# A change to a kernel

A Trainium2 kernel in raw Bass. Each change is traced through the code before it is run; then its result is given, and at the end why.

## The inputs

From the reference program:

~~~python
D_MODEL = 1024
BATCH = 1
SEQ = 1024
DEPTH = 2
F32 = jnp.float32
EPS = 1e-6
Q_BLOCK = 128
ROPE_THETA = 500000.0
ROT_FRACTION = 4
SSD_HEADS = 4
SSD_HEAD_DIM = 64
SSD_D_INNER = SSD_HEADS * SSD_HEAD_DIM
SSD_GROUPS = 2
SSD_STATE = 128
SSD_CONV = 4
SSD_CONV_DIM = SSD_D_INNER + 2 * SSD_GROUPS * SSD_STATE
SSD_CHUNK = 128
DSA_HEADS = 4
DSA_HEAD_DIM = 64
IDX_HEADS = 8
IDX_DIM = 64
IDX_TOPK_MAX = 256
MLA_HEADS = 4
MLA_Q_RANK = 256
MLA_KV_RANK = 128
MLA_NOPE = 64
MLA_ROPE = 32
MLA_V = 64
FOX_HEADS = 4
FOX_HEAD_DIM = 64
FOX_FORGET_BIAS_INIT = 2.0
MIX_WIDTH = SSD_D_INNER + DSA_HEADS * DSA_HEAD_DIM + MLA_HEADS * MLA_V + FOX_HEADS * FOX_HEAD_DIM
IN_COLS = sum(IN_SPLITS)
MOE_GROUPS = 4
MOE_EXPERTS_PER_GROUP = 8
MOE_EXPERTS = MOE_GROUPS * MOE_EXPERTS_PER_GROUP
MOE_TOPK = 2
MOE_FF = 256
MOE_BLOCK = 128
kernel_name = 'hybrid_ssd_dsa_mla_fox_hmoe'
~~~

The reference program's inputs, by name, type and shape:

~~~text
x: float32 [1, 1024, 1024]
positions: int32 [1, 1024]
norm_mix: float32 [2, 1024]
w_in: float32 [2, 1024, 3184]
ssd_conv_w: float32 [2, 4, 768]
ssd_conv_b: float32 [2, 768]
ssd_dt_bias: float32 [2, 4]
ssd_a_log: float32 [2, 4]
ssd_d: float32 [2, 4]
ssd_norm: float32 [2, 256]
mla_q_norm: float32 [2, 256]
mla_w_uq: float32 [2, 256, 384]
mla_kv_norm: float32 [2, 128]
mla_w_ukv: float32 [2, 128, 512]
fox_f_bias: float32 [2, 4]
w_out: float32 [2, 1024, 1024]
norm_ffn: float32 [2, 1024]
router_group_w: float32 [2, 1024, 4]
router_group_b: float32 [2, 4]
router_expert_w: float32 [2, 1024, 32]
router_expert_b: float32 [2, 32]
expert_w_gate: float32 [2, 32, 1024, 256]
expert_w_up: float32 [2, 32, 1024, 256]
expert_w_down: float32 [2, 32, 256, 1024]
final_norm: float32 [1024]
~~~

## The kernel

This version passes the check below. Parts that the changes do not touch are left out, as marked.

~~~python
from contextlib import ExitStack
import numpy as np
import concourse.bass as bass
from concourse import mybir
F32 = mybir.dt.float32
I32 = mybir.dt.int32
BF16 = mybir.dt.bfloat16
F16 = mybir.dt.float16
ALU = mybir.AluOpType
ACT = mybir.ActivationFunctionType
AX_X = mybir.AxisListType.X
P = 128
EPS = 1e-6
NEG = -1e30
DEPTH, SEQ, D = 2, 1024, 1024
T = SEQ // P
K = D // P
HALF = 512
NH, HD = 4, 64
# ... lines 20 to 25 left out
GROUPS, PER_GROUP, FF = 4, 8, 256
EXPERTS = GROUPS * PER_GROUP
N_ASSIGN = 2 * SEQ
OVER = N_ASSIGN // P - 1
NW = 4
QUADS = EXPERTS // NW
SINGLES = EXPERTS // 2
HALF_P = P // 2
QUAD_UNITS = 3
QUAD_SINGLES = QUAD_UNITS - 1
UNITS = QUADS * QUAD_UNITS
BLOCKS = UNITS + OVER
SLOT_ROWS = BLOCKS + 1
# ... lines 39 to 41 left out
class Ring:
    def __init__(self):
        self.n = 0
    def next(self):
        self.n += 1
        return self.n - 1
class Chain:
    def __init__(self, eng, sem):
        self.eng, self.sem, self.n = eng, sem, 0
# ... lines 51 to 56 left out
def trunk(nc, x_in, positions, norm_mix, w_in, conv_w, conv_b, dt_bias, a_log, ssd_d, ssd_norm,
# ... lines 58 to 61 left out
    with ctx:
        def sb(name, shape, dt=F32):
            return ctx.enter_context(nc.sbuf_tensor(name, shape, dt))
        X = sb("residual", [P, T, D])
        HT = sb("normed_cols", [P, K, SEQ])
        YT = sb("heads_cols", [P, K, SEQ])
        WR = sb("w_ring", [P, 2, K, HALF])
# ... lines 69 to 72 left out
        before = sb("before", [P, P], BF16)
# ... lines 74 to 99 left out
        def g(off, *shape, dt=F32, parts=P):
            n = int(np.prod(shape))
            v = G[0:parts, off:off + n]
            if dt is not F32:
                v = v.bitcast(dt)
            if len(shape) == 2:
                v = v.rearrange("p (a b) -> p a b", a=shape[0])
            if len(shape) == 3:
                v = v.rearrange("p (a b c) -> p a b c", a=shape[0], b=shape[1])
            return v
        PS = [ctx.enter_context(nc.psum_tensor(f"bank{i}", [P, 2 * HALF], F32)) for i in range(4)]
        def bank(i):
            return PS[i // 2][:, (i % 2) * HALF:(i % 2 + 1) * HALF]
        layer_sems = []
        def sem(name):
            s = ctx.enter_context(nc.semaphore(name))
            layer_sems.append(s)
            return s
# ... lines 118 to 124 left out
        first_w = ctx.enter_context(nc.semaphore("first_w"))
        setup_dma2 = ctx.enter_context(nc.semaphore("setup_dma2"))
# ... lines 127 to 140 left out
        tr_ready = sem("tr_ready")
        tr_taken = [sem("tr_taken_vec"), sem("tr_taken_act")]
# ... lines 143 to 151 left out
        v2p = sem("vec_to_pe")
        p2v = sem("pe_to_vec")
# ... lines 154 to 196 left out
        over_idx = sem("over_idx")
# ... lines 198 to 200 left out
        xg_in = [sem(f"xg_in{i}") for i in range(QUAD_UNITS)]
        gu_in = [sem(f"gu_in{i}") for i in range(NW)]
        dn_in = [sem(f"dn_in{i}") for i in range(NW)]
        x_turned_lo = sem("x_turned_lo")
        x_turned = sem("x_turned")
        x_lo = sem("x_lo")
        x_hi = sem("x_hi")
        gu_done = sem("gu_done")
        gate_done = sem("gate_done")
        act_done = sem("act_done")
        a_turned = sem("a_turned")
        a_taken = sem("a_taken")
        dn_done = sem("dn_done")
        y_lo = sem("y_lo")
# ... lines 215 to 221 stand in the diff
        def barrier(eng, k):
            eng.drain().then_inc(phase_done, 1)
            reached(eng, k)
        def settled(eng, s, value):
            eng.wait_ge(s, value)
            eng.sem_inc(wait_carrier, 1)
        def wait_later(eng, s, value):
            if not (isinstance(value, int) and value == 0):
                eng.wait_ge(s, value)
# ... lines 231 to 238 left out
        CHUNKS = [
# ... lines 240 to 248 left out
        SSD_CHUNKS, DSA_CHUNKS, LATER_CHUNKS = (0, 1, 2), (3, 4), (5, 6, 7)
# ... lines 250 to 309 left out
        at, junk_at = 8640, 10944
# ... lines 311 to 383 left out
        def stats(tile, h, n, field):
            at = NH * (tile % 2) + h
# ... lines 386 to 399 left out
        wts = g(16600, 2, T)
        dest_i = g(16616, 2, T, dt=I32)
        idx_i = g(16640, SLOT_ROWS, dt=I32)
        normed = g(4096, T, D)
        row_hot = g(12288, T * P, dt=F16).rearrange("p (k n t) -> p k n t", k=2, n=P)
        row_of_slot = g(13312, T * P // 2, dt=F16).rearrange("p (n t) -> p n t", n=P)
        blk_of_slot = g(13824, T * SLOT_ROWS // 2, dt=F16).rearrange("p (n t) -> p n t", n=SLOT_ROWS)
        blk_hot = g(14336, T * SLOT_ROWS, dt=F16).rearrange("p (k n t) -> p k n t", k=2, n=SLOT_ROWS)
        slot_at = g(15104, 2 * T, dt=F16).rearrange("p (a b) -> p a b", a=2)
# ... lines 409 to 417 left out
        key_col, rank_col, base_tmp, base_col, low_col = (g(15520 + i, 1, parts=EXPERTS) for i in range(5))
        base_diag, low_diag, at_rank = (g(15528 + 16 * i, EXPERTS // 2, dt=BF16, parts=EXPERTS) for i in range(3))
        order_i = g(16760, EXPERTS, dt=I32)
        ROUTED = ((0, 4), (4, 6), (6, T))
        WAIT_CHOICE, WAIT_ORDER, WAIT_TABLES, WAIT_ROWS = 14, 9, 24, 28
        Wgu = [buf.rearrange("p a b -> p (a b)").rearrange("p (g k n) -> p g k n", g=2, k=K)
               for buf in (WR[:, 0, :, :], WR[:, 1, :, :], HT[:, 0:4, :], HT[:, 4:8, :])]
        Wd = [YT[:, 2 * i:2 * i + 2, :] for i in range(NW)]
# ... lines 426 to 431 stand in the diff
        sg = g(13312, QUAD_UNITS, FF)
# ... lines 433 to 444 stand in the diff
                sp.dma_start(pos_i, positions.rearrange("b (t p) -> p (b t)", p=P)).then_inc(pos_in, 16)
            sp.dma_start(gain[:, :], norm_mix[0, :].unsqueeze(0).to_broadcast([P, D])).then_inc(gain_in, 16)
# ... lines 447 to 462 stand in the diff
                    if c >= 2:
                        sp.wait_ge(w_used, c - 1)
                    at = 0
                    spans = CHUNKS[c][0] if c < OUT_CHUNK else [((c - OUT_CHUNK) * HALF, (c - OUT_CHUNK + 1) * HALF)]
                    src = w_in if c < OUT_CHUNK else w_out
                    for a, b in spans:
                        sp.dma_start(WR[:, c % 2, :, at:at + b - a],
# ... lines 470 to 476 left out
                for i, v in enumerate((dt_bias, a_log, f_bias)):
                    sp.dma_start(head_par[:, i, :], v[l, :].unsqueeze(0).to_broadcast([P, NH])).then_inc(params_in, 16)
                sp.dma_start(dskip[:, :], ssd_d[l, :].unsqueeze(0).to_broadcast([P, NH])).then_inc(params_in, 16)
                sp.dma_start(rbias[:, 0:GROUPS], rg_b[l, :].unsqueeze(0).to_broadcast([P, GROUPS])).then_inc(params_in, 16)
                sp.dma_start(rbias[:, GROUPS:], re_b[l, :].unsqueeze(0).to_broadcast([P, EXPERTS])).then_inc(params_in, 16)
                for c in range(2, 7):
                    load_chunk(c)
                first = sum(1 for _ in uses(SSD_CHUNKS + DSA_CHUNKS))
                later = list(uses(LATER_CHUNKS))
                for i, (c, use, part, last_use) in enumerate(later):
                    width, name, hs = use[3] if use[0] == "row" else HALF, use[1], slice(part * HALF, (part + 1) * HALF)
                    sp.wait_ge(proj_taken, first + i + 1)
# ... lines 489 to 499 left out
                sp.wait_ge(proj_taken, first + len(later))
                sp.dma_start(HT[64:66, :, :].rearrange("p k (c n) -> p (k c) n", n=P),
                             ones[64:66, :].unsqueeze(1).to_broadcast([2, K * T, P])).then_inc(fox_fixed, 16)
                sp.dma_start(HT[0:HD, :, :], fox_qk_dram.rearrange("(h d) s -> d h s", d=HD)).then_inc(fox_in, 16)
# ... lines 504 to 516 left out
                for i in range(2):
                    sp.dma_start(fox_v[i].rearrange("p t h d -> p t (h d)"),
                                 fox_v_dram[i * HALF:(i + 1) * HALF, :].rearrange("(t p) n -> p t n", p=P)).then_inc(fox_in, 16)
                reached(sp, PHASE["fox"])
# ... lines 521 to 527 stand in the diff
                    sp.dma_start(h2_dram[t * P:(t + 1) * P, :], normed[:, t, :]).then_inc(h2_out, 16)
                sp.dma_start(gain[:, :], gains_dram[l + 1, :].unsqueeze(0).to_broadcast([P, D])).then_inc(gain_in, 16)
                sp.wait_ge(out_ready, 2 * T)
                def load_gu(e, s):
                    sp.dma_start(Wgu[s][:, 0, :, :], w_gate[l, e].rearrange("(p k) n -> p k n", k=K)).then_inc(gu_in[s], 16)
                    sp.dma_start(Wgu[s][:, 1, :, :], w_up[l, e].rearrange("(p k) n -> p k n", k=K)).then_inc(gu_in[s], 16)
                def load_dn(e, s):
                    sp.dma_start(Wd[s], w_down[l, e].rearrange("(p k) n -> p k n", k=2)).then_inc(dn_in[s], 16)
# ... lines 536 to 548 left out
                def store_y(u, block, s):
                    sp.wait_ge(y_lo, u + 1)
                    settled(sp, y_hi, u + 1)
                    sp.dma_start(ys_dram[bass.ds(block * P, P), :], yb[:, s, :]).then_inc(y_out[s], 16)
                with sp.Fori(0, QUADS - 1) as quad:
                    for i, ws in enumerate(UNIT_W):
                        u = quad * QUAD_UNITS + i
                        next_ranks = [quad * 2 + (2 + w) if i < QUAD_SINGLES else quad * 2 + (SINGLES + w) for w in ws]
                        which = [chosen_expert(rank) for rank in next_ranks]
                        settled(sp, gu_done, u + 1)
                        for w, e in zip(ws, which):
                            load_gu(e, w)
                        settled(sp, dn_done, u + 1)
# ... lines 562 to 567 stand in the diff
                with sp.Fori(0, OVER) as j:
                    with sp.If(n_over > j):
# ... lines 570 to 585 stand in the diff
                        sp.dma_start(out[0, t * P:(t + 1) * P, :], normed[:, t, :]).then_inc(out_stored, 16)
                layer_end(sp, l)
            sp.wait_ge(out_stored, 16 * T)
        @block.gpsimd
        def _(pool):
# ... lines 591 to 618 left out
            with pool.Fori(0, DEPTH) as l:
# ... lines 620 to 640 left out
                for u in range(UNITS):
                    s = u % QUAD_UNITS
                    at = unit_block(u // QUAD_UNITS, s)
                    if u >= QUAD_UNITS:
                        pool.wait_ge(x_turned, u - QUAD_UNITS + 1)
# ... lines 646 to 673 stand in the diff
        @block.tensor
        def _(pe):
            tr = Ring()
            def turn(pieces, wait=None):
                r = tr.next()
                if r >= 2:
                    pe.wait_ge(tr_taken[r % 2], r // 2)
                for col, rows, src in pieces:
                    last = pe.transpose(bank(4 + r % 2)[0:rows, col:col + src.shape[0]], src,
                                        ident[0:src.shape[0], 0:src.shape[0]])
                last.then_inc(tr_ready, 1)
                return r
            def use_product(out, c, use, part, steps=range(K)):
                kind, _, at, width = use
# ... lines 688 to 696 left out
            def turn_normed(first, then=lambda n: None):
                for t in range(T):
                    pe.wait_ge(rows_normed, first + t + 1)
# ... lines 700 to 707 left out
            def setup_use(n):
                if n == 0:
                    pe.wait_ge(first_w, 32)
# ... lines 711 to 713 left out
            with pe.Fori(0, DEPTH) as l:
                tr, proj, lg, och = Ring(), Ring(), Ring(), Ring()
# ... lines 716 to 732 left out
                def attend(*kinds, extra=None):
# ... lines 734 to 770 left out
                    def pair_values(both):
# ... lines 772 to 776 left out
                        for u in sorted({u for u, _, _ in both}):
                            for r in turned[u]:
                                pe.wait_ge(tr_taken[r % 2], r // 2 + 1)
                        for b in range(t + 1):
                            for i, (u, of_unit, h) in enumerate(both):
                                at = (of_unit * (t + 1) + b) * P
# ... lines 783 to 799 left out
                def forget_sums(t, h):
                    if (t, h) == (4, 0):
                        pe.wait_ge(fox_logs, 1)
                        r = tr.next()
                        pe.wait_ge(tr_taken[r % 2], r // 2)
# ... lines 805 to 810 left out
                        m.then_inc(tr_ready, 1)
# ... lines 812 to 842 left out
                def chunk_rows(c):
# ... lines 844 to 847 left out
                    for h in range(NH):
                        at = ssd_dd[c % 2][:, h * P:(h + 1) * P]
# ... lines 850 to 890 left out
                first = proj.n
# ... lines 892 to 956 left out
                pe.wait_ge(v2p, 3)
                turn_rows(lambda t, b: rowE[:, t, b * P:(b + 1) * P], 3)
                pe.wait_ge(tr_taken[(tr.n - 1) % 2], (tr.n - 1) // 2 + 1)
                pe.wait_ge(tr_taken[tr.n % 2], (tr.n - 2) // 2 + 1)
# ... lines 961 to 981 left out
                for c in range(2):
                    slot = (OUT_CHUNK + c) % 2
                    pe.wait_ge(w_loaded[slot], 16 * (sum(len(CHUNKS[x][0]) for x in range(2 + slot, OUT_CHUNK, 2)) + 1))
# ... lines 985 to 996 left out
                def route_tile(t):
                    if t == 0:
                        pe.wait_ge(router_w, 32)
                    for r in (tr.n - 2, tr.n - 1):
                        pe.wait_ge(tr_taken[r % 2], r // 2 + 1)
# ... lines 1002 to 1004 left out
                    if any(t == b - 1 for _, b in ROUTED):
                        m.then_inc(p2v, 1)
# ... lines 1007 to 1043 left out
                pe.wait_ge(v2p, 4)
                ranks(0, ROUTED[-1][0])
                keep_busy(WAIT_CHOICE)
                pe.wait_ge(v2p, 5)
                ranks(ROUTED[-1][0], T).then_inc(p2v, 1)
                keep_busy(WAIT_ORDER)
                pe.wait_ge(v2p, 6)
                places().then_inc(p2v, 1)
                keep_busy(WAIT_TABLES)
                for k in range(2):
                    pe.wait_ge(v2p, 7 + k)
# ... lines 1055 to 1057 left out
                m.then_inc(p2v, 1)
# ... lines 1059 to 1064 left out
                def turn_x_hi(u, s):
                    wait_later(pe, x_hi, u)
                    for k in range(4):
                        m = pe.transpose(bank(1)[:, k * P:(k + 1) * P], xg[:, s, 4 + k:D:K], ident[:, :])
                    m.then_inc(x_turned, 1)
                def rows_of(ws, i):
                    return slice(0, P) if len(ws) == 1 else slice(i * HALF_P, (i + 1) * HALF_P)
                def gate_up(u, ws, s, n):
                    pe.wait_ge(x_lo, u + 1)
                    pe.wait_ge(x_hi, u + 1)
                    for w in ws:
                        pe.wait_ge(gu_in[w], 32 * n)
                    for k in range(K):
                        for i, w in enumerate(ws):
                            rows = rows_of(ws, i)
                            m = pe.matmul(gu_bank(s)[rows, :], xgT[:, s, k, rows], Wgu[w][:, :, k, :],
                                          start=(k == 0), stop=(k == K - 1))
                    m.then_inc(gu_done, 1)
                def turn_a(u, s):
                    pe.wait_ge(act_done, u + 1)
                    wait_later(pe, a_taken, u)
                    for k in range(2):
                        m = pe.transpose(bank(4)[:, k * P:(k + 1) * P], av[:, s, k:FF:2], ident[:, :])
                    m.then_inc(a_turned, 1)
                def down(u, ws, s, n):
                    pe.wait_ge(a_taken, u + 1)
                    for w in ws:
                        pe.wait_ge(dn_in[w], 16 * n)
                    wait_later(pe, y_lo, u)
                    wait_later(pe, y_hi, u)
                    for h in range(2):
                        for k in range(2):
                            for i, w in enumerate(ws):
                                rows = rows_of(ws, i)
# ... lines 1099 to 1104 stand in the diff
                def quad_of(q, first=False, last=False):
                    for i, ws in enumerate(UNIT_W):
                        u, nx, before_ = q * QUAD_UNITS + i, (i + 1) % QUAD_UNITS, (i - 1) % QUAD_UNITS
                        gate_up(u, ws, i, q + 1)
                        finish = not (first and i == 0)
                        if finish:
                            turn_a(u - 1, before_)
# ... lines 1112 to 1117 stand in the diff
                quad_of(1)
                with pe.Fori(2, QUADS - 1) as quad:
                    quad_of(quad)
                quad_of(QUADS - 1, last=True)
                turn_a(UNITS - 1, QUAD_UNITS - 1)
                down(UNITS - 1, UNIT_W[-1], QUAD_UNITS - 1, QUADS)
                n_over = pe.value_load(over_i[0:1, 0:1], min_val=0, max_val=OVER)
                with pe.Fori(0, OVER) as j:
# ... lines 1126 to 1134 stand in the diff
                        if n == 0:
                            settled(pe, first_w, (l + 2) * 32)
                        first_use(n)
                turn_normed(T, next_use)
                layer_end(pe, l)
        @block.scalar
        def _(act):
# ... lines 1142 to 1148 left out
            def take(put):
                r = tr.next()
                if r % 2 == 1:
                    act.wait_ge(tr_ready, r + 1)
                    put(bank(4 + r % 2)).then_inc(tr_taken[1], 1)
            def copy_to(dst, rows=P, width=HALF, scale=None):
                def put(b):
                    src = b[0:rows, 0:width]
                    if len(dst.shape) == 3:
                        src = src.rearrange("p (a b) -> p a b", a=dst.shape[1])
                    if scale is None:
                        return act.activation(dst, src, ACT.Copy)
                    return act.activation(dst, src, ACT.Copy, scale=scale)
                return put
            def norm_tile(t, n):
                act.activation(normed[:, t, :], X[:, t, :], ACT.Square, accum_out=ss[:, t:t + 1]).then_inc(squares, 1)
                act.wait_ge(tile_mean, n)
                act.activation(rstd[:, t:t + 1], ss2[:, t:t + 1], ACT.Sqrt).then_inc(tile_root, 1)
# ... lines 1167 to 1177 stand in the diff
                    act.wait_ge(x_in_sem[t // 2], 16)
                    norm_tile(t, t + 1)
                if t >= 1:
                    take_tile(t - 1)
            layer_end(act, -1)
            with act.Fori(0, DEPTH) as l:
                tr, proj, lg, och = Ring(), Ring(), Ring(), Ring()
# ... lines 1185 to 1192 left out
                def attend(*kinds, extra=None):
# ... lines 1194 to 1202 left out
                    def spread_sums(tile):
                        act.wait_ge(o_ready, tile + 1)
                        act.activation(spread[:, tile % 2, :], bank(6 + tile % 2)[:, 256:512], ACT.Copy).then_inc(sums_spread, 1)
                    for u in range(len(units) + 3):
# ... lines 1207 to 1210 left out
                        if u < len(units):
# ... lines 1212 to 1216 left out
                            if u >= 2:
                                act.wait_ge(tr_ready, last_turn[u - 2])
# ... lines 1219 to 1261 left out
                def put_filling(i):
                    n = proj.next()
                    act.wait_ge(proj_ready, n + 1)
                    act.activation(rowC[:, i, :], ssd_proj[:, 0:456], ACT.Copy).then_inc(proj_taken, 1)
# ... lines 1266 to 1305 left out
                def relu_unit(u):
                    _, _, c0, c1 = IDX_UNITS[u]
                    n = lg.next()
                    at, w = (n % 2) * HALF, c1 - c0
# ... lines 1310 to 1329 left out
                def put_later(i):
# ... lines 1331 to 1336 left out
                    scale = HD ** -0.5 if name in (("foxqk", 0), ("foxqk", 1)) else 1.0
# ... lines 1338 to 1340 left out
                    act.activation(stage[:, i % 4, 0:width], later_bank(n)[:, 0:width], ACT.Copy,
                                   scale=scale).then_inc(proj_taken, 1)
# ... lines 1343 to 1413 left out
                for t in range(T):
                    n = proj.next()
                    act.wait_ge(proj_ready, n + 1)
                    if t >= 2:
                        act.wait_ge(tr_ready, tr.n)
                    act.activation(q_rows[:, t % 2, :], proj_bank(n)[:, 0:NH * DQ], ACT.Copy).then_inc(proj_taken, 1)
# ... lines 1420 to 1424 left out
                    act.activation(vM[:, t, :, :], kv[:, :, NOPE:], ACT.Copy).then_inc(proj_taken, 1)
# ... lines 1426 to 1440 left out
                act.sem_inc(a2v, 1)
                def take_x(u, s):
                    act.wait_ge(x_turned_lo, u + 1)
                    act.activation(xgT[:, s, 0:4, :], bank(0).rearrange("p (k n) -> p k n", k=4), ACT.Copy).then_inc(x_lo, 1)
# ... lines 1445 to 1454 stand in the diff
                        u, nx, before_ = q * QUAD_UNITS + i, (i + 1) % QUAD_UNITS, (i - 1) % QUAD_UNITS
# ... lines 1456 to 1483 stand in the diff
            chain = Chain(dve, setup_vec)
            dve.wait_ge(pos_in, 16)
            dve.wait_ge(setup_pool, 16)
            chain(dve.memset(one_i, 1))
            chain(dve.memset(YT[:, 0, :], 0.0))
# ... lines 1489 to 1511 left out
            def take(put):
                r = tr.next()
                if r % 2 == 0:
                    dve.wait_ge(tr_ready, r + 1)
                    put(bank(4 + r % 2)).then_inc(tr_taken[0], 1)
            def copy_to(dst, rows=P, width=HALF, scale=None):
                def put(b):
                    src = b[0:rows, 0:width]
                    if len(dst.shape) == 3:
                        src = src.rearrange("p (a b) -> p a b", a=dst.shape[1])
                    if scale is None:
                        return dve.tensor_copy(dst, src)
                    return dve.tensor_scalar(dst, src, scale, None, ALU.mult)
                return put
            def norm_tile(t, square, n):
                dve.wait_ge(squares, square)
                chain(dve.tensor_scalar(ss2[:, t:t + 1], ss[:, t:t + 1], 1.0 / D, EPS, ALU.mult, ALU.add))
                dve.sem_inc(tile_mean, 1)
                dve.wait_ge(tile_root, n)
                chain(dve.reciprocal(rstd[:, t:t + 1], rstd[:, t:t + 1]))
                dve.scalar_tensor_tensor(normed[:, t, :], X[:, t, :], rstd[:, t:t + 1], gain[:, :],
                                         ALU.mult, ALU.mult).then_inc(rows_normed, 1)
            def take_tile(t):
                for b in range(0, K, 4):
                    take(copy_to(HT[:, b:b + 4, t * P:(t + 1) * P]))
            tr = Ring()
# ... lines 1538 to 1545 left out
            with dve.Fori(0, DEPTH) as l:
                tr, lg, och = Ring(), Ring(), Ring()
# ... lines 1548 to 1561 left out
                def attend(*kinds, extra=None):
# ... lines 1563 to 1570 left out
                    def invert_sums(both):
# ... lines 1572 to 1576 left out
                        dve.reciprocal(inverses[:, h // 2, :, :],
                                       stats(tile, h, 2, 2).unsqueeze(2).to_broadcast([P, 2, HD])).then_inc(sums_inverted, 1)
# ... lines 1579 to 1605 left out
                dve.wait_ge(tr_ready, r + 1)
                dve.tensor_copy(par[:, :], bank(4)[:, 0:35]).then_inc(tr_taken[0], 1)
# ... lines 1608 to 1628 left out
                dve.sem_inc(v2p, 1)
                barrier(dve, PHASE["ssd_proj"])
                dve.wait_ge(p2v, 1)
# ... lines 1632 to 1714 left out
                def score(u):
                    t, pair, c0, c1 = IDX_UNITS[u]
                    n = lg.next()
                    at, w = (n % 2) * HALF, c1 - c0
# ... lines 1719 to 1825 left out
                def pick_and_norm(t, h):
# ... lines 1827 to 1840 left out
                    if (t, h) == (4, 2):
                        rows_turn = tr.n
                        take(copy_to(forget_rows[:, 0, :], rows=T * NH, width=P))
                        dve.wait_ge(tr_taken[rows_turn % 2], rows_turn // 2 + 1)
# ... lines 1845 to 1870 left out
                dve.sem_inc(v2p, 1)
# ... lines 1872 to 1903 left out
                def choose(i):
                    a, b = ROUTED[i]
                    n = b - a
                    dve.wait_ge(p2v, 2 + i)
# ... lines 1908 to 1928 left out
                    if i >= 1:
                        dve.sem_inc(v2p, 1)
# ... lines 1931 to 1951 left out
                dve.wait_ge(p2v, 5)
# ... lines 1953 to 1963 left out
                dve.sem_inc(v2p, 1)
                dve.wait_ge(p2v, 6)
# ... lines 1966 to 1986 left out
                at_i = dest_i.rearrange("p k t -> p (k t)")
# ... lines 1988 to 1990 left out
                for k in range(2):
                    ks = slice(k * T, (k + 1) * T)
                    chain(dve.tensor_tensor(blk_hot[:, k, :, :], blk_of_slot, slot_at[:, 1:2, ks].to_broadcast([P, SLOT_ROWS, T]),
                                            ALU.is_equal))
                    chain(dve.tensor_tensor(blk_hot[:, k, :, :], blk_hot[:, k, :, :],
                                            tok_h.unsqueeze(1).to_broadcast([P, SLOT_ROWS, T]), ALU.mult))
                    chain(dve.tensor_tensor(row_hot[:, k, :, :], row_of_slot, slot_at[:, 0:1, ks].to_broadcast([P, P, T]),
                                            ALU.is_equal))
                    dve.sem_inc(v2p, 1)
# ... lines 2000 to 2007 stand in the diff
                chain(dve.tensor_scalar(over_f[:, :], over_f[:, :], float(EXPERTS - 1), None, ALU.min))
                chain(dve.tensor_copy(over_i[:, :], over_f[:, :]))
                dve.sem_inc(idx_ready, 1)
                dve.wait_ge(a2v, 5)
                chain(dve.tensor_reduce(gp, msk[:, :, 0:GROUPS], AX_X, ALU.add))
                chain(dve.tensor_scalar(t8, w2, 1.0, None, ALU.add))
# ... lines 2014 to 2033 stand in the diff
                        if not (first and i == 0):
                            take_a(u - 1, before_)
# ... lines 2036 to 2070 stand in the diff
        'router_group_w', 'router_group_b', 'router_expert_w', 'router_expert_b', 'expert_w_gate', 'expert_w_up',
        'expert_w_down', 'final_norm']
def kernel(**inputs):
    import concourse.bacc as bacc
# ... lines 2075 to 2092 left out
~~~

## The check

Each version is built for the chip and then run in the instruction-level simulator with its race detector on. The run must end, and the outputs must be finite and agree with the reference within bounds. A version can fail by a data race, a semaphore race, a deadlock, NaN or inf, wrong values, a read of memory that it has not written, or a refusal by the build. The simulator fills memory that was never written with NaN and refuses most reads of bytes that still belong to an earlier tile.

## Change 1, to the kernel above

~~~diff
--- before.py
+++ after.py
@@ -215,7 +215,7 @@
         y_hi = sem("y_hi")
         y_out = [sem(f"y_out{i}") for i in range(QUAD_UNITS)]
         back_in = [sem(f"back_in{t}") for t in range(T)]
-        back_used = sem("back_used")
+        slot_weights = sem("slot_weights")
         block = ctx.enter_context(nc.Block())
         def reached(eng, k):
             eng.wait_ge(phase_done, 3 * (k + 1))
@@ -426,6 +426,17 @@
         over_f = g(16700, OVER + 1)
         over_i = g(16720, OVER + 1, dt=I32)
         idx_cur = g(16740, 1, dt=I32)
+        w_cur = g(16741, 1)
+        slot_w = g(16928, SLOT_ROWS)
+        row_hot_w = g(12288, T * P, dt=BF16).rearrange("p (k n t) -> p k n t", k=2, n=P)
+        w_hot = g(2592, 3 * T * SLOT_ROWS, dt=BF16).rearrange("p (k i n t) -> p k i n t", k=2, i=3, n=SLOT_ROWS)
+        w_parts = g(3552, 3 * T, dt=BF16).rearrange("p (i k t) -> p i k t", i=3, k=2)
+        w_rest = g(3584, 2, T)
+        blk_one = g(3616, T * SLOT_ROWS // 2, dt=BF16).rearrange("p (n t) -> p n t", n=SLOT_ROWS)
+        late = g(3784, 2 * T)
+        at_f = g(3800, 2 * T)
+        early_i = g(16968, 2, T, dt=I32)
+        late_i = g(16984, 2, T, dt=I32)
         xg = g(4096, QUAD_UNITS, D)
         xgT = g(7168, QUAD_UNITS * K, P).rearrange("p (s k) n -> p s k n", s=QUAD_UNITS)
         yb = g(10240, QUAD_UNITS, D)
@@ -433,12 +444,14 @@
         av = g(14080, QUAD_UNITS, FF)
         aT = g(14848, QUAD_UNITS * 2, P).rearrange("p (s k) n -> p s k n", s=QUAD_UNITS)
         UNIT_W = ((0,), (1,), (2, 3))
+        OVER_W = 2
         def gu_bank(s):
             return bank((2, 3, 5)[s])
+        def weights_of(block):
+            return slot_w[:, block:block + 1]
         def unit_block(q, i):
             return QUAD_SINGLES * q + i if i < QUAD_SINGLES else SINGLES + q
-        back = [(g(0, T // 2, D)[:, t, :] if t < T // 2 else g(12288, T // 2, D)[:, t - T // 2, :], YT[:, t, :])
-                for t in range(T)]
+        TURN_ORDER = [(0, 0), (1, 0), (2, 0)] + [at for t in range(T) for at in ((t, 1), (t + 3, 0)) if at[0] < T]
         @block.sync
         def _(sp):
             with nc.allow_non_contiguous_dma(reason="1024 positions, once"):
@@ -447,16 +460,17 @@
             for i in range(T // 2):
                 sp.dma_start(X[:, 2 * i:2 * i + 2, :],
                              x_in[0, 2 * i * P:(2 * i + 2) * P, :].rearrange("(t p) d -> p t d", p=P)).then_inc(x_in_sem[i], 16)
-            def load_first(l):
-                for c in range(2):
-                    a, b = CHUNKS[c][0][0]
-                    sp.dma_start(WR[:, c, :, 0:b - a], w_in[l, :, a:b].rearrange("(k p) n -> p k n", p=P)).then_inc(first_w, 16)
-            load_first(0)
+            def load_first(l, c):
+                a, b = CHUNKS[c][0][0]
+                sp.dma_start(WR[:, c, :, 0:b - a], w_in[l, :, a:b].rearrange("(k p) n -> p k n", p=P)).then_inc(first_w, 16)
+            for c in range(2):
+                load_first(0, c)
             sp.dma_start(gains_dram[0:DEPTH, :], norm_mix).then_inc(gains_in, 16)
             sp.dma_start(gains_dram[DEPTH:, :], final_norm.unsqueeze(0)).then_inc(gains_in, 16)
             sp.wait_ge(setup_zero, 1)
-            sp.dma_start(ys_dram[UNITS * P:, :].rearrange("(a p) d -> p a d", p=P),
-                         YT[:, 0:1, :].to_broadcast([P, SLOT_ROWS - UNITS, D])).then_inc(setup_dma2, 16)
+            for a, b in ((SINGLES - QUAD_SINGLES, SINGLES), (UNITS - 1, SLOT_ROWS)):
+                sp.dma_start(ys_dram[a * P:b * P, :].rearrange("(a p) d -> p a d", p=P),
+                             YT[:, 0:1, :].to_broadcast([P, b - a, D])).then_inc(setup_dma2, 16)
             layer_end(sp, -1)
             with sp.Fori(0, DEPTH) as l:
                 def load_chunk(c):
@@ -521,7 +535,7 @@
                 sp.dma_start(gain[:, :], norm_ffn[l, :].unsqueeze(0).to_broadcast([P, D])).then_inc(gain_in, 16)
                 sp.dma_start(rw[:, :, 0:GROUPS], rg_w[l].rearrange("(k p) n -> p k n", p=P)).then_inc(router_w, 16)
                 sp.dma_start(rw[:, :, GROUPS:], re_w[l].rearrange("(k p) n -> p k n", p=P)).then_inc(router_w, 16)
-                sp.wait_ge(setup_dma2, 16)
+                sp.wait_ge(setup_dma2, 32)
                 sp.wait_ge(gains_in, 32)
                 for t in range(T):
                     sp.wait_ge(rows_normed, t + 1)
@@ -562,6 +576,11 @@
                         for w, e in zip(ws, which):
                             load_dn(e, w)
                         store_y(u, unit_block(quad, i), i)
+                for c in range(2):
+                    sp.wait_ge(gu_done, UNITS - QUAD_UNITS + c + 1)
+                    with sp.If(l < DEPTH - 1):
+                        load_first(nc.s_assert_within(l + 1, 1, DEPTH - 1,
+                                                      skip_runtime_bounds_check_because="the branch has l + 1 < DEPTH"), c)
                 for i in range(QUAD_UNITS):
                     store_y(UNITS - QUAD_UNITS + i, unit_block(QUADS - 1, i), i)
                 n_over = sp.value_load(over_i[0:1, 0:1], min_val=0, max_val=OVER)
@@ -570,16 +589,13 @@
                         u = j + UNITS
                         which = sp.value_load(over_i[0:1, bass.ds(j + 1, 1)], min_val=0, max_val=EXPERTS - 1)
                         settled(sp, gu_done, u)
-                        load_gu(which, 0)
+                        load_gu(which, OVER_W)
                         settled(sp, dn_done, u)
-                        load_dn(which, 0)
+                        load_dn(which, OVER_W)
                         store_y(u, u, 0)
                         settled(sp, y_out[0], (j + (QUADS + 1)) * 16)
                 for s in range(QUAD_UNITS):
                     sp.wait_ge(y_out[s], 16 * QUADS)
-                with sp.If(l < DEPTH - 1):
-                    load_first(nc.s_assert_within(l + 1, 1, DEPTH - 1,
-                                                   skip_runtime_bounds_check_because="the branch has l + 1 < DEPTH"))
                 with sp.If(l > DEPTH - 2):
                     for t in range(T):
                         sp.wait_ge(rows_normed, T + t + 1)
@@ -646,28 +662,38 @@
                     pool.indirect_dma_start(
                         out=xg[:, s, :], out_offset=None, in_=h2_dram,
                         in_offset=bass.IndirectOffsetOnAxis(ap=idx_i[:, at:at + 1], axis=0)).then_inc(xg_in[s], 16)
+                def add_rows(t, k, at_i, n):
+                    wait_later(pool, back_in[t], 16 * n)
+                    pool.indirect_dma_start(
+                        out=X[:, t, :], out_offset=None, in_=ys_dram,
+                        in_offset=bass.IndirectOffsetOnAxis(ap=at_i[:, k, t:t + 1], axis=0),
+                        bounds_check=SLOT_ROWS * P - 1, oob_is_err=False, compute_op=ALU.add).then_inc(back_in[t], 16)
                 pool.wait_ge(idx_ready, 2)
+                for s in range(QUAD_UNITS):
+                    pool.wait_ge(y_out[s], 16 * (QUADS - 1))
+                for w in range(NW):
+                    pool.wait_ge(dn_in[w], 16 * QUADS)
+                for t, k in TURN_ORDER:
+                    add_rows(t, k, early_i, k)
+                pool.wait_ge(slot_weights, 1)
                 n_over = pool.value_load(over_i[0:1, 0:1], min_val=0, max_val=OVER)
                 with pool.Fori(0, OVER) as j:
                     with pool.If(n_over > j):
                         u = j + UNITS
                         pool.wait_ge(x_turned, u)
                         pool.tensor_copy(idx_cur, idx_i[:, bass.ds(u, 1)]).then_inc(over_idx, 1)
-                        settled(pool, over_idx, j + 1)
+                        pool.tensor_copy(w_cur, slot_w[:, bass.ds(u, 1)]).then_inc(over_idx, 1)
+                        settled(pool, over_idx, j * 2 + 2)
                         pool.indirect_dma_start(
                             out=xg[:, 0, :], out_offset=None, in_=h2_dram,
                             in_offset=bass.IndirectOffsetOnAxis(ap=idx_cur, axis=0)).then_inc(xg_in[0], 16)
                         settled(pool, y_out[0], (j + (QUADS + 1)) * 16)
                 for s in range(QUAD_UNITS):
                     pool.wait_ge(y_out[s], 16 * QUADS)
+                for t, k in TURN_ORDER:
+                    add_rows(t, k, late_i, 2 + k)
                 for t in range(T):
-                    for k in range(2):
-                        pool.indirect_dma_start(
-                            out=back[t][k], out_offset=None, in_=ys_dram,
-                            in_offset=bass.IndirectOffsetOnAxis(ap=dest_i[:, k, t:t + 1], axis=0)
-                        ).then_inc(back_in[t], 16)
-                for t in range(T):
-                    pool.wait_ge(back_in[t], 32)
+                    pool.wait_ge(back_in[t], 64)
                 nums = sorted(s.num for s in layer_sems)
                 pool.dma_reset(range(nums[0], nums[-1] + 1))
                 layer_end(pool, l)
@@ -1099,6 +1125,14 @@
                                 m = pe.matmul(bank(6 + h)[rows, :], aT[:, s, k, rows], Wd[w][:, k, h * HALF:(h + 1) * HALF],
                                               start=(k == 0), stop=(k == 1))
                     m.then_inc(dn_done, 1)
+                def weights_to_slots():
+                    pe.wait_ge(v2p, 9)
+                    for k in range(2):
+                        for t in range(T):
+                            m = pe.matmul(bank(7)[:, 0:3 * SLOT_ROWS].rearrange("p (i n) -> p i n", i=3),
+                                          row_hot_w[:, k, :, t], w_hot[:, k, :, :, t],
+                                          start=(k == 0 and t == 0), stop=(k == 1 and t == T - 1))
+                    m.then_inc(p2v, 1)
                 keep_busy(WAIT_ROWS)
                 turn_x_lo(0, 0, 1)
                 turn_x_hi(0, 0)
@@ -1112,6 +1146,8 @@
                         if not (last and i == QUAD_UNITS - 1):
                             turn_x_lo(u + 1, nx, q + 1 if nx else q + 2)
                             turn_x_hi(u + 1, nx)
+                        if first and i == 0:
+                            weights_to_slots()
                         if finish:
                             down(u - 1, UNIT_W[before_], before_, q + 1 if i else q)
                 quad_of(0, first=True)
@@ -1126,9 +1162,9 @@
                     with pe.If(n_over > j):
                         turn_x_lo(j + UNITS, 0, j + (QUADS + 1))
                         turn_x_hi(j + UNITS, 0)
-                        gate_up(j + UNITS, UNIT_W[0], 0, j + (QUADS + 1))
+                        gate_up(j + UNITS, (OVER_W,), 0, j + (QUADS + 1))
                         turn_a(j + UNITS, 0)
-                        down(j + UNITS, UNIT_W[0], 0, j + (QUADS + 1))
+                        down(j + UNITS, (OVER_W,), 0, j + (QUADS + 1))
                 barrier(pe, PHASE["experts"])
                 def next_use(n):
                     with pe.If(l < DEPTH - 1):
@@ -1167,11 +1203,6 @@
             def take_tile(t):
                 for b in range(0, K, 4):
                     take(copy_to(HT[:, b:b + 4, t * P:(t + 1) * P]))
-            def take_whole_tile(t):
-                for b in range(0, K, 4):
-                    r = tr.next()
-                    act.wait_ge(tr_ready, r + 1)
-                    copy_to(HT[:, b:b + 4, t * P:(t + 1) * P])(bank(4 + r % 2)).then_inc(tr_taken[r % 2], 1)
             tr = Ring()
             for t in range(T + 1):
                 if t < T:
@@ -1445,10 +1476,10 @@
                 def gate(u, s):
                     act.wait_ge(gu_done, u + 1)
                     act.activation(sg[:, s, :], gu_bank(s)[:, 0:FF], ACT.Silu).then_inc(gate_done, 1)
-                def take_y(u, s, n):
+                def take_y(u, s, n, scale):
                     act.wait_ge(dn_done, u + 1)
                     wait_later(act, y_out[s], n * 16)
-                    act.activation(yb[:, s, 0:HALF], bank(6), ACT.Copy).then_inc(y_lo, 1)
+                    act.activation(yb[:, s, 0:HALF], bank(6), ACT.Copy, scale=scale).then_inc(y_lo, 1)
                 take_x(0, 0)
                 def quad_of(q, first=False, last=False):
                     for i in range(QUAD_UNITS):
@@ -1456,28 +1487,28 @@
                         gate(u, i)
                         if not (last and i == QUAD_UNITS - 1):
                             take_x(u + 1, nx)
+                        if first and i == 1:
+                            act.wait_ge(slot_weights, 1)
                         if not (first and i == 0):
-                            take_y(u - 1, before_, q if i else q - 1)
-                quad_of(0, first=True)
-                quad_of(1)
-                with act.Fori(2, QUADS - 1) as quad:
-                    quad_of(quad)
-                quad_of(QUADS - 1, last=True)
-                take_y(UNITS - 1, QUAD_UNITS - 1, QUADS - 1)
+                            before_q = q if i else q - 1
+                            take_y(u - 1, before_, before_q, weights_of(unit_block(before_q, before_)))
+                for q in range(QUADS):
+                    quad_of(q, first=(q == 0), last=(q == QUADS - 1))
+                take_y(UNITS - 1, QUAD_UNITS - 1, QUADS - 1, weights_of(unit_block(QUADS - 1, QUAD_UNITS - 1)))
                 act.wait_ge(idx_ready, 2)
                 n_over = act.value_load(over_i[0:1, 0:1], min_val=0, max_val=OVER)
                 with act.Fori(0, OVER) as j:
                     with act.If(n_over > j):
                         take_x(j + UNITS, 0)
                         gate(j + UNITS, 0)
-                        take_y(j + UNITS, 0, j + QUADS)
+                        take_y(j + UNITS, 0, j + QUADS, w_cur)
                 barrier(act, PHASE["experts"])
                 for t in range(T + 1):
                     if t < T:
-                        act.wait_ge(back_used, t + 1)
+                        act.wait_ge(back_in[t], 64)
                         norm_tile(t, T + t + 1)
                     if t >= 1:
-                        take_whole_tile(t - 1)
+                        take_tile(t - 1)
                 layer_end(act, l)
         @block.vector
         def _(dve):
@@ -2000,8 +2031,22 @@
                 dve.wait_ge(p2v, 7)
                 chain(dve.tensor_copy(idx_i, bank(2)[:, 0:SLOT_ROWS]))
                 dve.sem_inc(idx_ready, 1)
+                def take_x(u, s):
+                    dve.wait_ge(x_turned, u + 1)
+                    dve.tensor_copy(xgT[:, s, 4:8, :], bank(1).rearrange("p (k n) -> p k n", k=4)).then_inc(x_hi, 1)
+                def gated(u, s):
+                    dve.wait_ge(gate_done, u + 1)
+                    dve.tensor_tensor(av[:, s, :], sg[:, s, :], gu_bank(s)[:, FF:2 * FF], ALU.mult).then_inc(act_done, 1)
+                def take_a(u, s):
+                    dve.wait_ge(a_turned, u + 1)
+                    dve.tensor_copy(aT[:, s, :, :], bank(4)[:, 0:2 * P].rearrange("p (k n) -> p k n", k=2)).then_inc(a_taken, 1)
+                def take_y(u, s, n, scale):
+                    dve.wait_ge(dn_done, u + 1)
+                    wait_later(dve, y_out[s], n * 16)
+                    dve.tensor_scalar(yb[:, s, HALF:], bank(7), scale, None, ALU.mult).then_inc(y_hi, 1)
+                take_x(0, 0)
                 chain(dve.tensor_scalar(over_f[:, 0:1], obase[:, EXPERTS - 1:EXPERTS], float(-FIRST_OVER), None, ALU.add))
-                past = g(12288, OVER, EXPERTS)
+                past = g(2080, OVER, EXPERTS)
                 chain(dve.tensor_tensor(past, obase[:, :].unsqueeze(1).to_broadcast([P, OVER, EXPERTS]),
                                         iota[:, FIRST_OVER:FIRST_OVER + OVER].unsqueeze(2).to_broadcast([P, OVER, EXPERTS]), ALU.is_le))
                 chain(dve.tensor_reduce(over_f[:, 1:OVER + 1], past, AX_X, ALU.add))
@@ -2014,20 +2059,34 @@
                 chain(dve.tensor_tensor(gp, gp, t8, ALU.mult))
                 chain(dve.reciprocal(wts[:, 0, :], gp))
                 chain(dve.tensor_tensor(wts[:, 1, :], wts[:, 0, :], w2, ALU.mult))
-                def take_x(u, s):
-                    dve.wait_ge(x_turned, u + 1)
-                    dve.tensor_copy(xgT[:, s, 4:8, :], bank(1).rearrange("p (k n) -> p k n", k=4)).then_inc(x_hi, 1)
-                def gated(u, s):
-                    dve.wait_ge(gate_done, u + 1)
-                    dve.tensor_tensor(av[:, s, :], sg[:, s, :], gu_bank(s)[:, FF:2 * FF], ALU.mult).then_inc(act_done, 1)
-                def take_a(u, s):
-                    dve.wait_ge(a_turned, u + 1)
-                    dve.tensor_copy(aT[:, s, :, :], bank(4)[:, 0:2 * P].rearrange("p (k n) -> p k n", k=2)).then_inc(a_taken, 1)
-                def take_y(u, s, n):
-                    dve.wait_ge(dn_done, u + 1)
-                    wait_later(dve, y_out[s], n * 16)
-                    dve.tensor_copy(yb[:, s, HALF:], bank(7)).then_inc(y_hi, 1)
-                take_x(0, 0)
+                chain(dve.tensor_copy(w_parts[:, 0, :, :], wts[:, :, :]))
+                chain(dve.tensor_tensor(w_rest, wts[:, :, :], w_parts[:, 0, :, :], ALU.subtract))
+                chain(dve.tensor_copy(w_parts[:, 1, :, :], w_rest))
+                chain(dve.tensor_tensor(w_parts[:, 2, :, :], w_rest, w_parts[:, 1, :, :], ALU.subtract))
+                for k in range(2):
+                    chain(dve.tensor_tensor(blk_one, blk_of_slot, slot_at[:, 1:2, k * T:(k + 1) * T].to_broadcast([P, SLOT_ROWS, T]),
+                                            ALU.is_equal))
+                    chain(dve.tensor_tensor(w_hot[:, k, :, :, :], blk_one.unsqueeze(1).to_broadcast([P, 3, SLOT_ROWS, T]),
+                                            w_parts[:, :, k, :].unsqueeze(2).to_broadcast([P, 3, SLOT_ROWS, T]), ALU.mult))
+                chain(dve.tensor_copy(row_hot_w, row_hot))
+                dve.sem_inc(v2p, 1)
+                FIRST_LATE, SINGLES_LATE = UNITS - 1, SINGLES - QUAD_SINGLES
+                at_blk = slot_at[:, 1, :]
+                chain(dve.tensor_copy(at_f, dest_i.rearrange("p k t -> p (k t)")))
+                chain(dve.tensor_scalar(late, at_blk, float(SINGLES_LATE), None, ALU.is_ge))
+                chain(dve.scalar_tensor_tensor(late, at_blk, float(SINGLES), late, ALU.is_lt, ALU.mult))
+                chain(dve.scalar_tensor_tensor(late, at_blk, float(FIRST_LATE), late, ALU.is_ge, ALU.max))
+                chain(dve.tensor_scalar(late, late, float(2 ** 20), None, ALU.mult))
+                chain(dve.tensor_tensor(early_i.rearrange("p k t -> p (k t)"), late, at_f, ALU.add))
+                chain(dve.tensor_scalar(late, late, -1.0, float(2 ** 20), ALU.mult, ALU.add))
+                chain(dve.tensor_tensor(late_i.rearrange("p k t -> p (k t)"), late, at_f, ALU.add))
+                def spread_weights():
+                    dve.wait_ge(p2v, 8)
+                    parts = [bank(7)[:, i * SLOT_ROWS:(i + 1) * SLOT_ROWS] for i in range(3)]
+                    chain(dve.tensor_copy(slot_w, parts[2]))
+                    chain(dve.tensor_tensor(slot_w, slot_w, parts[1], ALU.add))
+                    chain(dve.tensor_tensor(slot_w, slot_w, parts[0], ALU.add))
+                    dve.sem_inc(slot_weights, 1)
                 def quad_of(q, first=False, last=False):
                     for i in range(QUAD_UNITS):
                         u, nx, before_ = q * QUAD_UNITS + i, (i + 1) % QUAD_UNITS, (i - 1) % QUAD_UNITS
@@ -2036,35 +2095,29 @@
                         gated(u, i)
                         if not (last and i == QUAD_UNITS - 1):
                             take_x(u + 1, nx)
+                        if first and i == 0:
+                            spread_weights()
                         if not (first and i == 0):
-                            take_y(u - 1, before_, q if i else q - 1)
-                quad_of(0, first=True)
-                quad_of(1)
-                with dve.Fori(2, QUADS - 1) as quad:
-                    quad_of(quad)
-                quad_of(QUADS - 1, last=True)
+                            before_q = q if i else q - 1
+                            take_y(u - 1, before_, before_q, weights_of(unit_block(before_q, before_)))
+                for q in range(QUADS):
+                    quad_of(q, first=(q == 0), last=(q == QUADS - 1))
                 take_a(UNITS - 1, QUAD_UNITS - 1)
-                take_y(UNITS - 1, QUAD_UNITS - 1, QUADS - 1)
+                take_y(UNITS - 1, QUAD_UNITS - 1, QUADS - 1, weights_of(unit_block(QUADS - 1, QUAD_UNITS - 1)))
                 n_over = dve.value_load(over_i[0:1, 0:1], min_val=0, max_val=OVER)
                 with dve.Fori(0, OVER) as j:
                     with dve.If(n_over > j):
                         take_x(j + UNITS, 0)
                         gated(j + UNITS, 0)
                         take_a(j + UNITS, 0)
-                        take_y(j + UNITS, 0, j + QUADS)
+                        take_y(j + UNITS, 0, j + QUADS, w_cur)
                 barrier(dve, PHASE["experts"])
                 dve.wait_ge(gain_in, 32)
-                def combine(t):
-                    dve.wait_ge(back_in[t], 32)
-                    for k in range(2):
-                        chain(dve.scalar_tensor_tensor(X[:, t, :], back[t][k], wts[:, k, t:t + 1],
-                                                       X[:, t, :], ALU.mult, ALU.add))
-                    dve.sem_inc(back_used, 1)
-                combine(0)
-                for t in range(T):
-                    if t + 1 < T:
-                        combine(t + 1)
-                    norm_tile(t, 4 * T + t + 1, T + t + 1)
+                for t in range(T + 1):
+                    if t < T:
+                        norm_tile(t, 4 * T + t + 1, T + t + 1)
+                    if t >= 1:
+                        take_tile(t - 1)
                 layer_end(dve, l)
 _INS = ['x', 'positions', 'norm_mix', 'w_in', 'ssd_conv_w', 'ssd_conv_b', 'ssd_dt_bias', 'ssd_a_log', 'ssd_d',
         'ssd_norm', 'mla_q_norm', 'mla_w_uq', 'mla_kv_norm', 'mla_w_ukv', 'fox_f_bias', 'w_out', 'norm_ffn',
~~~

### Trace

1. The hunks in order.
 - Semaphore `back_used` is replaced by `slot_weights`.
 - New `G` views: `w_cur`, `slot_w`, `row_hot_w`, `w_hot`, `w_parts`, `w_rest`, `blk_one`, `late`, `at_f`, `early_i`, `late_i`. `OVER_W`, `weights_of` and `TURN_ORDER` are added and `back` is dropped.
 - `load_first` takes `c`. The zeroing of `ys_dram` is two DMAs, `setup_dma2` to 32.
 - SP prefetches next-layer chunks at `gu_done`. Overflow units use weight slot 2.
 - Pool adds `ys_dram` rows directly into `X`, in an early and a late pass, and copies `w_cur`.
 - PE gains `weights_to_slots` on bank 7, with `v2p` 9 and `p2v` 8.
 - ACT and DVE scale y by slot weight, unroll the quads, and share the final `take_tile`.
 - DVE hoists `take_x(0, 0)`, moves `past` to 2080, and builds the weight and index tables.

2. Constants: T=8, OVER=15, QUADS=8, UNITS=24, SLOT_ROWS=40, SINGLES=16. Sizes in fp32 words: `w_hot` is 960 words, 1920 halves = 2·3·40·8, at 2592..3552. `w_parts` is 24 words, 48 halves, to 3576. `w_rest` is 3584..3600, `blk_one` 3616..3776, `late` 3784..3800, `at_f` 3800..3816, `past` 2080..2560. `slot_w` is 16928..16968, `early_i` to 16984, `late_i` to 17000. `w_cur` at 16741 follows `idx_cur`. These are mutually disjoint. The size of `G` and the homes of `obase`, `msk`, `gp` are left out, so nothing is claimed there.

3. Does `yb` or `sg` overwrite tables still needed? `row_hot_w` 12288..13312 is exactly `yb` slot 2, first written by `take_y` of unit 2, after `slot_weights`. `blk_of_slot` 13824..13984 lies in `sg` slot 2. ACT writes that in `gate(2, 2)`, after `if first and i == 1: act.wait_ge(slot_weights, 1)`. `slot_at` 15104..15120 lies in `aT` slot 1, written by DVE after its own chained reads. `sg` slots 0 and 1 cover only `row_of_slot`, whose last reader precedes `v2p` 8. All close.

4. Cast in place: `tensor_copy(row_hot_w, row_hot)` has equal element sizes and equal addresses, and the PE readers of `row_hot` finished by `p2v` 7. Its values are 0 or 1, exact in bf16. The weights split into three bf16 parts, and each real slot receives one token, so the summed product reproduces the fp32 weight closely.

5. Counters: `v2p` reaches 8 through `7 + k`, then 9. `choose` waits `p2v` 2..4, then come 5, 6, 7, and `spread_weights` waits 8. PE order is gate_up(0), turn_x(1), weights_to_slots; turn_x_hi(1) needs `x_hi` 1, supplied by the hoisted `take_x(0, 0)`. That needs `x_turned` 1, hence `idx_ready` 1 but not `idx_ready` 2. No cycle appears.

6. Bank 7: could `down(0)` overwrite the weight sums while DVE reads them? `down` waits `a_taken` 1, incremented by `take_a(0)` in DVE trip i=1, after `spread_weights` in trip i=0. No. The 120 columns fit one bank and one start flag opens the group. Each `spread_weights` operation has at most one PSUM input, which the Trainium skill's PSUM page requires.

7. Scalars: the ScalarE page allows a per-partition pointer scale, and `tensor_scalar` takes `[P,1]`. ACT reads `slot_w` only after `slot_weights`. The unrolled waits for `y_out[s]` are q·16: 0 skipped, 16 at q=1, 112 at q=7, as before. `unit_block(7, 2)`=23.

8. Overflow: slot 2 held 8 loads, so n=j+9 gives `gu_in` 32·9 and `dn_in` 16·9 at j=0. `settled(sp, gu_done, 24+j)` frees the weights. `w_cur` is written under `over_idx` 2j+2 and rewritten only after `y_out[0]` for that unit, so its readers are done.

9. Prefetch: `WR[:,0]` is `Wgu[0]`, last read by unit 21. The wait for c=0 is 24-3+0+1=22, which is unit 21 complete; for c=1 it is 23, unit 22. Overflow no longer touches slots 0 or 1. `first_w` still gains 32 per layer, matching `(l + 2) * 32`.

10. Accumulation: for each t the increments are ordered. Early k=0 waits nothing and k=1 waits 16; late k=0 waits 32 and k=1 waits 48; readers wait 64. `TURN_ORDER` begins (0,0),(1,0),(2,0),(0,1),(3,0), in the middle reaches (4,1),(7,0), and ends (5,1),(6,1),(7,1): 16 entries, each pair once, with (t,0) before (t,1). The DMA page requires a wait between accumulates to the same bytes, and it is present. An accumulating DMA belongs on GpSimd, which is the issuer.

11. Are `early_i` and `late_i` written when Pool reads them? `idx_ready` 2 precedes their computation. However, Pool also waits `y_out[s]` ≥ 112. Those stores wait on `y_hi`, which DVE increments only after the chained index arithmetic. The dependency closes transitively.

12. Which rows does the early pass need? Quads 0..6 write blocks 0..13 and 16..22. The last quad writes 14, 15 and 23; overflow writes 24 onward. The mask is 14 ≤ block < 16 or block ≥ 23, the exact complement. Late rows get +2^20, beyond 40·128-1, and are dropped with `oob_is_err=False`; the late pass inverts this. The integers are exact in fp32. Each assignment is added once.

13. Can the early gather race with the last-quad `store_y`? Stores to 14, 15 and 23 may be in flight while Pool gathers, with nothing ordering them. The addressed rows are disjoint by step 12. A detector that charged the whole `in_=ys_dram` view would object. The zeroing, now of exactly 14..15 and 23..39, initialises, with the stores of quads 0..6, the whole view before the early pass, which suggests that the full view is treated as read at least for unwritten memory. On actual addresses there is no conflict, yet this remains the open risk. The Trainium skill does not say how such a read is charged.

14. `y_out[s]` ≥ 112 cannot be filled by the eighth store, since `take_y` at q=7 itself waits 112 before that store. `dn_in[w]` ≥ 128 likewise: overflow loads follow `dn_done` 24, and PE waited 128 before that.

15. Final norm: ACT waits `back_in[t]` 64. DVE reads `X` after `squares`, which follows it. `normed` overlaps `yb`, but 64 implies every `y_out` wait passed on Pool. The transposes now use parity `take`: DVE even, ACT odd, each incrementing the `tr_taken` entry PE waits on. Both engines run norm(t) then take(t-1). PE's turn of t-1 needs `rows_normed`, already given, and `tr_taken` from earlier takes, so trips 0, 4 and 8 all progress. Agreement of the two `tr` counters before this point rests on omitted lines, though both engines call `take` alike in the printed parts.

16. Setup: two zero DMAs of 2 and 17 blocks; `setup_dma2` 32 is awaited before any `store_y`. DVE zeroes `YT[:, 0, :]` before `setup_zero`.

17. Weighing: no certain fault was found. The riskiest new access is the early gather of `ys_dram` beside the last-quad stores. It is closed on real addresses by the `late` mask in `early_i` with `bounds_check`. The forecast is a pass, with a data race report on the DRAM tensor as the main alternative.

Verdict before the run: it passes the check (chance of passing: 66 in 100).

### Result

The version passed the check.

## Why change 1 passed

A near version failed with a data race:

~~~text
PsumBankConflict: PSUM bank conflict (core 0): DVE READ(bank2) and the earlier PE WRITE(bank2) both use PSUM bank 4, partitions 0-31, and nothing orders them: the earlier instruction is PE instruction #2613 and engine DVE is only synchronized with PE instructions through #2593.
Prior Instruction I-4746 :  PE Matmult out=[dt.float32@bank2_set+256:[[1024, 128], [1, 120]]] in=[dt.bfloat16@group_arena_set+6147:[[34048, 128], [8, 120]], dt.bfloat16@group_arena_set+25603:[[34048, 128], [8, 128]]] start_tensor_calc=False stop_tensor_calc=False tile_size=(128, 128) tile_position=(0, 0) 
[cut]
~~~

From that version to this one (the hunks that bear on the fault; 2 others are left out):

~~~diff
--- before.py
+++ after.py
@@ -1129,5 +1130,5 @@
                     for k in range(2):
                         for t in range(T):
-                            m = pe.matmul(bank(4)[:, HALF // 2:HALF // 2 + 3 * SLOT_ROWS].rearrange("p (i n) -> p i n", i=3),
+                            m = pe.matmul(bank(7)[:, 0:3 * SLOT_ROWS].rearrange("p (i n) -> p i n", i=3),
                                           row_hot_w[:, k, :, t], w_hot[:, k, :, :, t],
                                           start=(k == 0 and t == 0), stop=(k == 1 and t == T - 1))
@@ -1146,5 +1147,5 @@
                             turn_x_lo(u + 1, nx, q + 1 if nx else q + 2)
                             turn_x_hi(u + 1, nx)
-                        if first and i == 1:
+                        if first and i == 0:
                             weights_to_slots()
                         if finish:
@@ -2082,5 +2083,5 @@
                 def spread_weights():
                     dve.wait_ge(p2v, 8)
-                    parts = [bank(4)[:, HALF // 2 + i * SLOT_ROWS:HALF // 2 + (i + 1) * SLOT_ROWS] for i in range(3)]
+                    parts = [bank(7)[:, i * SLOT_ROWS:(i + 1) * SLOT_ROWS] for i in range(3)]
                     chain(dve.tensor_copy(slot_w, parts[2]))
                     chain(dve.tensor_tensor(slot_w, slot_w, parts[1], ALU.add))
@@ -2095,5 +2096,5 @@
                         if not (last and i == QUAD_UNITS - 1):
                             take_x(u + 1, nx)
-                        if first and i == 1:
+                        if first and i == 0:
                             spread_weights()
                         if not (first and i == 0):
~~~

The tight place is where the 120 weight sums sit in PSUM, and when. This version writes them into `bank(7)[:, 0:3 * SLOT_ROWS]` in trip i=0. `v2p` 9 precedes the matmuls, and DVE reads after `p2v` 8. The bank's next writer, `down(0)`, needs `a_taken` 1. DVE raises that in trip i=1, after `spread_weights`.

The near version put the sums in bank 4 from column 256 in trip i=1. PE there ran `turn_a(0)`, `turn_x_lo(2)`, `turn_x_hi(2)`, then the weight matmuls. `take_a(0)` reads columns 0 to 255 of bank 4 and waits only for `a_turned` 1. PE's later printed waits, `x_hi` 2 and `v2p` 9, are both met by DVE work before that read.

Matmul #2613 has offsets 6147 and 25603, which are `w_hot` and `row_hot_w` at k=1, t=3, the twelfth matmul. Eight x transposes and twelve matmuls after #2593 give #2613, so #2593 is likely the last transpose of `turn_a(0)` and the DVE read likely `take_a(0)`. Disjoint columns do not help: the message charges the bank, and the Trainium skill's PSUM page states collisions per bank and quadrant.

Two other hunks differ and are left out of the diff; their separate effect is not run.

On a chip. No chip run of this version is shown, and a pass in the simulator leaves that open.

The trace in hindsight. The forecast was right. Step 6 decided it: it follows `a_taken` 1 back past `spread_weights` before `down(0)` can write bank 7. It asked only about that later writer; the `v2p` 9 wait orders DVE's earlier bank reads before the matmuls.



The pass settles step 13's doubt for the simulator on this input: the early gather beside the last stores was accepted. That it "suggests that the full view is treated as read" stays a guess. Step 11 leans on the omitted body of `Chain`, step 15 on omitted `tr` counts, step 16 on the omitted increment of `setup_zero`.

To carry over. When a matmul result is placed in spare columns of a PSUM bank that another engine still reads, check for a semaphore path from that read to the matmul, for the whole bank; the producer's other waits may all be met before the read.
